# A change to a kernel

A Trainium2 kernel in raw Bass. Each change is traced through the code before it is run; then its result is given, and at the end why.

## The inputs

From the reference program:

~~~python
D_MODEL = 1024
BATCH = 1
SEQ = 512
DEPTH = 1
CTX_LEN = 256
GRID_W = 64
EPS = 1e-6
CHUNK = 128
A_GROUPS = 8
A_WIDTH = 1024
A_GROUP_DIM = A_WIDTH // A_GROUPS
N_HEADS = 16
N_KV_HEADS = 4
HEAD_DIM = 64
B_WIDTH = N_HEADS * HEAD_DIM
KV_WIDTH = N_KV_HEADS * HEAD_DIM
WINDOW = 128
BLOCK = 128
ROPE_BASE = 10000.0
N_EXPERTS = 16
CAPACITY_FACTOR = 2
D_EXPERT = 2048
OFF_U = 0
OFF_VA = OFF_U + A_WIDTH
OFF_Q = OFF_VA + A_WIDTH
OFF_K = OFF_Q + B_WIDTH
OFF_VB = OFF_K + KV_WIDTH
OFF_GATE = OFF_VB + KV_WIDTH
IN_COLS = OFF_GATE + 2 * D_MODEL
N_META = 16
N_DIR = 2
RWKV_HEADS = 8
RWKV_WIDTH = RWKV_HEADS * HEAD_DIM
DECAY_LORA = 64
ICL_LORA = 64
GATE_LORA = 160
LNX_EPS = 64e-5
ATTN_Q_HEADS = 8
ATTN_KV_HEADS = 2
ATTN_GROUP = ATTN_Q_HEADS // ATTN_KV_HEADS
ATTN_Q_WIDTH = ATTN_Q_HEADS * HEAD_DIM
ATTN_KV_WIDTH = ATTN_KV_HEADS * HEAD_DIM
Q_BLOCK = 128
ROPE_THETA = 10000.0
AXIS_DIM = HEAD_DIM // 2
AXIS_FREQS = AXIS_DIM // 2
D_FF = 4 * D_MODEL
NORM_EPS = 1e-6
def setup_inputs(seed=0):
    out = dict(first_inputs(seed))
    for name, value in second_inputs(seed + 1).items():
        if name != "x":
            out[name + "_2"] = value
    for name, value in third_inputs(seed + 2).items():
        if name != "x":
            out[name + "_3"] = value
    return out
def setup_inputs(seed=0):
    import zlib
    import numpy as np
    out = dict(_drawn_inputs(seed))
    spreads = {}
    factors = {'norm1_g': 2.829,
     'b_merge_gate': 8.0,
     'gmlp_ln_g': 4.497,
     'gmlp_ln_b': 8.0,
     'b_spatial': 8.0,
     'attn_sink': 64.0,
     'norm2_g': 3.139,
     'k_norm_g_2': 2.892,
     'pre_norm_3': 8.0,
     'post_norm_3': 8.0,
     'even_conv_b_3': 64.0,
     'ret_gn_3': 200.0,
     'q_a_norm_3': 8.0,
     'kv_a_norm_3': 8.0}
    for name, (base, spread) in spreads.items():
        noise = np.random.default_rng([zlib.crc32(name.encode()), seed]).standard_normal(out[name].shape)
        drawn = base * np.exp(spread * noise) if base else spread * noise
        out[name] = __import__('jax').numpy.asarray(drawn.astype(out[name].dtype))
    for name, factor in factors.items():
        out[name] = (out[name] * factor).astype(out[name].dtype)
    return out
~~~

## The kernel

This version passes the check below. Parts that the changes do not touch are left out, as marked.

~~~python
from contextlib import ExitStack, contextmanager
import numpy as np
import concourse.bass as bass
from concourse import mybir
ALU = mybir.AluOpType
ACT = mybir.ActivationFunctionType
AX = mybir.AxisListType
F32 = mybir.dt.float32
I32 = mybir.dt.int32
P = 128
D = 1024
KC = D // P
# ... lines 13 to 16 left out
SLOTS = 4
SLOT_COLS = 512
# ... lines 19 to 22 left out
LB = 64
NBLK = 9
# ... lines 25 to 27 left out
    ident = np.eye(P)
# ... lines 29 to 31 left out
    for half, m in ((16, rot16), (32, rot32)):
# ... lines 33 to 54 left out
    before = np.where(a[None] >= a[:, None], 0, neg)
    after = np.where(a[None] <= a[:, None], 0, neg)
    return [*grid_tables(), ("window", np.concatenate([before, np.zeros((P, P)), after, np.zeros((P, CTX))], 1)),
            ("late", np.concatenate([before, np.zeros((P, P + CTX))], 1)), ("iota", np.tile(np.arange(1, CAP + 1), (P, 1)))]
def second_constants():
    p, f = np.arange(P)[:, None] % LB, np.arange(LB)[None]
    before = [p < f, p > f]
# ... lines 62 to 84 left out
    at, where = 0, {}
# ... lines 86 to 97 left out
        self.sem, self.base, self.sent = sem, 0, 0
    def add(self, by):
        self.sent += by
        return by
    def at(self, n):
        return self.base + n
# ... lines 104 to 106 left out
class Chain:
    def __init__(self, engine, count):
        self.engine, self.count = engine, count
    def __call__(self, ins):
        ins.then_inc(self.count.sem, self.count.add(1))
        self.engine.wait_ge(self.count.sem, self.count.at(self.count.sent))
# ... lines 113 to 128 left out
        self.psum = ctx.enter_context(nc.psum_tensor("banks", [P, BANKS * 512], F32))
        self.bank = [self.psum[:, 512 * i:512 * i + 512] for i in range(BANKS)]
# ... lines 131 to 140 left out
        self.dve_step, self.act_step, self.pool_step = count("dve_step"), count("act_step"), count("pool_step")
# ... lines 142 to 145 left out
        self.side = [{k: count(f"side{i}_{k}") for k in ("squared", "summed", "kept", "rooted", "inverse", "spread", "chunk", "shifted", "step")}
                     for i in range(6)]
# ... lines 148 to 165 left out
        self.tiles, self.named, self.issued, self.done = [], {}, 0, 0
# ... lines 167 to 175 left out
        at = self.pcols[name] + i
        return self.param[rows, at:at + 1]
    def use_params(self, which, at=0):
# ... lines 179 to 183 left out
    def plan(self, name, w, c0, c1, k0=0, k1=None, wide=SLOT_COLS):
# ... lines 185 to 209 left out
        self.slot, self.turn, self.before, last, turns = [], [], [], {}, [0] * slots
# ... lines 211 to 246 left out
    def __init__(self, core, jobs, banks=range(BANKS), before=(), lanes=(), loads=(), pool_too=False):
        self.pool_too, self.later = pool_too, 0
        self.core, self.banks, self.before, self.lanes, self.loads = core, list(banks), before, lanes, loads
        self.ready = {}
        self.emptied = {"act": core.read_act, "dve": core.read_dve}
        self.work, self.units, self.first = [], [], {}
        count, full, nb = {"act": 0, "dve": 0}, 0, len(self.banks)
# ... lines 254 to 272 left out
    def after(self, name, i, other, j, by=1):
# ... lines 274 to 276 left out
        sem = self.emptied[unit["by"]]
        engine.wait_ge(sem.sem, sem.at(unit["nth"]))
    def tensor(self, pe):
        core = self.core
        at = 0
# ... lines 282 to 305 left out
        core = self.core
# ... lines 307 to 312 left out
                                engine.wait_ge(core.group_full.sem, core.group_full.at(u["full"]))
# ... lines 314 to 326 left out
        for i, _ in enumerate(main):
# ... lines 328 to 330 left out
        for _, lane in lanes:
# ... lines 332 to 334 left out
        core = self.core
# ... lines 336 to 388 left out
def units_of(x, tokens, read, by="act", post=None, first=0):
# ... lines 390 to 403 left out
    def __init__(self, core, sems, x, kc, tokens, squares, out, gain, n, eps=1e-6, shift=None, square=None, post=None, banks=(0, 2, 6),
                 keep=None, root_at=32):
        self.parted = False
        self.core, self.s, self.x, self.kc, self.tokens, self.squares, self.out = core, core.side[sems], x, kc, tokens, squares, out
        self.gain, self.n, self.eps, self.shift, self.square, self.post = gain, n, eps, shift, square, post
        self.wide = min(4, kc) if kc != 3 else 2
        bank = lambda i: core.psum[:, 512 * i:]
# ... lines 411 to 414 left out
        sem = self.s["shifted" if self.shift else "chunk"]
# ... lines 416 to 426 left out
        core, s, mm, tokens = self.core, self.s, self.core.nc.tensor.matmul, self.tokens
# ... lines 428 to 438 left out
        pe.wait_ge(s["kept"].sem, s["kept"].at(1))
        for i, (t0, m) in enumerate(token_tiles(tokens)):
# ... lines 441 to 444 left out
        core, s, mm, tokens = self.core, self.s, self.core.nc.tensor.matmul, self.tokens
        if not self.parted:
            pe.wait_ge(s["inverse"].sem, s["inverse"].at(1))
        for i, (t0, m) in enumerate(token_tiles(tokens)):
# ... lines 449 to 453 left out
        core, s, nc, tokens = self.core, self.s, self.core.nc, self.tokens
# ... lines 455 to 460 left out
        nc.scalar.copy(self.keep[rows], self.part[rows]).then_inc(s["kept"].sem, s["kept"].add(1))
        yield
        act.wait_ge(s["summed"].sem, s["summed"].at(2))
        full, tail = tokens // P, tokens % P
        ins = root(core, self.root[:, 0:full], self.sums[:, 0:full], self.n, self.eps)
# ... lines 466 to 480 left out
        core, s, nc, tokens = self.core, self.s, self.core.nc, self.tokens
# ... lines 482 to 488 left out
        full, tail = tokens // P, tokens % P
        ins = nc.vector.reciprocal(self.root[:, 0:full], self.root[:, 0:full])
# ... lines 491 to 545 left out
    def __init__(self, core, sems, x, squares, gain_squared, gain, out, keeps, root, meta=None):
        self.core, self.s, self.x, self.squares, self.gain_squared, self.gain, self.out = core, core.side[sems], x, squares, gain_squared, gain, out
        self.keeps, self.meta = keeps, meta
        self.part, self.sums, self.second = core.bank[0:2], core.bank[2], core.bank[3]
        self.first, self.both, self.spread_meta = core.bank[5], core.bank[7], core.bank[6][:, SEQ - META:SEQ]
# ... lines 551 to 554 left out
        core, s, mm = self.core, self.s, self.core.nc.tensor.matmul
        ones, ident, first32 = core.c("common", "ones"), core.c("common", "ident"), core.c("common", "first32")
# ... lines 557 to 567 left out
        for i, kept in enumerate(("kept", "shifted")):
# ... lines 569 to 575 left out
        for to, r in ((self.both, self.r12), (self.first, self.r1)):
# ... lines 577 to 581 left out
        core, s, nc = self.core, self.s, self.core.nc
        act.wait_ge(s["summed"].sem, s["summed"].at(1))
        nc.scalar.copy(self.keeps[0], self.part[0]).then_inc(s["kept"].sem, s["kept"].add(1))
# ... lines 585 to 630 left out
        self.core, self.s, self.x, self.gain, self.out = core, core.side[sems], x, gain, out
# ... lines 632 to 636 left out
        core, s, mm, ident = self.core, self.s, self.core.nc.tensor.matmul, self.core.c("common", "ident")
# ... lines 638 to 650 left out
    def __init__(self, core, sems, x, chunks, tokens, squares, keep, sel, pick, per, n, eps, gain, out, banks, root, first=None,
                 after=None, scale=None, floor=None):
        self.after, self.scale, self.floor = after, scale, floor
        self.core, self.s, self.x, self.chunks, self.tokens, self.squares, self.keep = core, core.side[sems], x, chunks, tokens, squares, keep
        self.sel, self.pick, self.per, self.n, self.eps, self.gain, self.out, self.root = sel, pick, per, n, eps, gain, out, root
        self.groups = [range(c, min(c + 4, chunks)) for c in range(0, chunks, 4)]
        bank = lambda i: core.psum[:, 512 * i:]
# ... lines 658 to 662 left out
        core, s, mm, tokens, per = self.core, self.s, self.core.nc.tensor.matmul, self.tokens, self.per
        for i, cs in enumerate(self.groups):
            if i:
                pe.wait_ge(s["kept"].sem, s["kept"].at(i))
# ... lines 667 to 673 left out
            pe.wait_ge(s["kept"].sem, s["kept"].at(i + 1))
# ... lines 675 to 682 left out
        nb, ident = len(self.spread), core.c("common", "ident")
# ... lines 684 to 848 left out
    def read(eng, ps, ch, t0, t1):
        to = dst[0:ps.shape[0], ch, t0:t1]
        if eng == "act":
            return core.nc.scalar.copy(to, ps)
        return core.nc.vector.tensor_copy(to, ps)
# ... lines 854 to 870 left out
def attention(core, pairs, scale, rows, probs, dv, base=0, gate=None, rest=None):
# ... lines 872 to 880 left out
    TAIL, R = 1024, 1280
# ... lines 882 to 933 left out
                def product(h, b):
                    v, kp = heads[h][4][b]
                    at = 512 * h + b * P if b < 4 else TAIL + P * h
                    to = out[64 * h:64 * h + 64, 0:m] if one_pass else out[:, P * h:P * h + m]
                    return nc.tensor.matmul(to, v, (probs if b < 4 else rest)[i % 2][0:kp, at:at + m], start=b == 0, stop=b == len(heads[h][4]) - 1)
# ... lines 939 to 954 left out
            def take(i, h):
                m, heads = pairs[i][0], pairs[i][1]
                _, a, b, mask, _, sink = heads[h]
                st = stat[i % 2]
                if sink is not None:
                    nc.vector.tensor_copy(row[i % 2][h][0:m, b - base:b - base + 1], sink[0:m])
                dve.wait_ge(s_ready.sem, s_ready.at(2 * i + h + 1))
                if mask is None:
                    mask = core.zero[0:m].broadcast_to([m, b - a])
                nc.vector.tensor_tensor_reduce(out=row[i % 2][h][0:m, a - base:b - base], in0=score[h][0:m, a:b], in1=mask, scale=1.0,
                                               scalar=-3.0e38 if sink is None else sink[0:m], op0=ALU.add, op1=ALU.max,
                                               accum_out=st[0:m, 6 + h:7 + h]).then_inc(s_read.sem, s_read.add(1))
                dve.wait_ge(s_read.sem, s_read.at(s_read.sent))
                nc.vector.tensor_scalar(st[0:m, h:h + 1], st[0:m, 6 + h:7 + h], -scale, None, ALU.mult).then_inc(m_ready.sem, m_ready.add(1))
# ... lines 969 to 1328 left out
    def products(name, scratch, out, post=None, **how):
        return SevenProducts(core, name, halves_of_h, SEQ, in_spare, scratch, out, post, plain=False, sums_of=name, **how)
# ... lines 1331 to 1486 left out
    def square(self, act, p):
        s = self.s["squared"]
        pair = lambda t: t[:, 2 * p:2 * p + 2, :]
        return self.core.nc.scalar.activation(pair(self.squares), pair(self.x), ACT.Square).then_inc(s.sem, s.add(1))
# ... lines 1491 to 1579 left out
def experts(core, x, xtok, rank, aff, iota, gain, shift):
# ... lines 1581 to 1591 left out
    G, U, T, Y = core.bank[0:4]
# ... lines 1593 to 1770 left out
            def add(i):
                for ch in range(KC):
                    dve.wait_ge(moe["comb_full"].sem, moe["comb_full"].at(KC * i + ch + 1))
                    if i >= 1:
                        dve.wait_ge(moe["added"].sem, moe["added"].at(KC * (i - 1) + ch + 1))
                    nc.vector.scalar_tensor_tensor(out=x[:, ch, :], in0=CB[ch % 2][:, :], scalar=core.mod[:, 40 + ch, 0:1], in1=x[:, ch, :],
                                                   op0=ALU.mult, op1=ALU.add).then_inc(moe["added"].sem, moe["added"].add(1))
# ... lines 1778 to 1842 left out
class Gates(Side):
    def __init__(self, core, sems, z, weights, g, tokens, shifted):
        self.core, self.s, self.z, self.weights, self.g, self.tokens, self.shifted = core, core.side[sems], z, weights, g, tokens, shifted
# ... lines 1846 to 1857 left out
    def act(self, act):
# ... lines 1859 to 1864 left out
        for i, (c, a, b) in enumerate(self.units):
            act.wait_ge(s["summed"].sem, s["summed"].at(i + 1))
            nc.scalar.copy(self.g[:, c, a:b], self.core.bank[6 + i % 2][:, 0:b - a]).then_inc(s["chunk"].sem, s["chunk"].add(1))
# ... lines 1868 to 1871 left out
def second_block(core):
    nc, dram = core.nc, core.dram
    X, H, S2, S3, S4, S5, S6 = [s.rearrange("p (k t) -> p k t", k=KC) for s in core.slab]
# ... lines 1875 to 1879 left out
    raw, z = [S2, S3], [S4, S5]
# ... lines 1881 to 1919 left out
    flat = lambda t: Carve(t[:, :, :].rearrange("p k c -> p (k c)"))
    of_keys, of_receptances, of_values, fourth = flat(slot_of("rwkv_k")), flat(slot_of("rwkv_r")), flat(slot_of("rwkv_v")), flat(core.ring[SLOTS - 1])
    c = Carve(core.slabs[:, core.slab_cols:4 * core.slab_cols])
# ... lines 1923 to 1929 stand in the diff
    factors_of = lambda w, p, bank: Factors(core, w, p, lora, (S5[:, 4, :], S5[:, 5, :]), icl, S5[:, 6, :], S5[:, 7, :], goes_on, core.bank[bank])
    ahead_of_tiles = factors_of(pieces[0], 0, 4)
    def factor_inputs(what, engine):
# ... lines 1933 to 2008 left out
    sums_of_h = HalfSums(q2, core.dve_step, lambda dve: dve.wait_ge(again.s["chunk"].sem, again.s["chunk"].at(KC)))
# ... lines 2010 to 2043 left out
    raw = [pair_of(S2, 2 * i) for i in range(2)]
# ... lines 2045 to 2081 left out
class SevenProducts:
    ORDER = (4, 1, 6, 7, 2, 5, 3)
    READ = {4: "held", 1: "copied", 6: "u2", 7: "u3", 2: "out11", 5: "out22", 3: "out12"}
    def __init__(self, core, name, x, tokens, sums, scratch, out, post=None, by="act", ready=None, x_ready=None, plain=True, behind=None, sums_of=None,
# ... lines 2086 to 2095 left out
        for _, cw, group in core.named[name]:
# ... lines 2097 to 2099 left out
            for c in range(0, cw, 2 * wide):
                A = [[w[:, h * k:h * k + h, c + wide * i:c + wide * i + wide] for k in range(2)] for i in range(2)]
# ... lines 2102 to 2124 left out
    def follow(self, done, uses, banks):
# ... lines 2126 to 2136 left out
        totals.update(product=7 * new - finals, sums=0 if self.sums_of else 1, plain=4 * self.plain, plain_read=4 * self.plain, rows=self.count if self.post else 0,
                      scaled=new if self.scaled else 0)
# ... lines 2139 to 2159 left out
    def to(self, p, i, j):
        a, b = self.halves[j]
        if self.rows:
            return self.out(p)[:, a // P:b // P, 2 * P * i:2 * P * i + 2 * P]
        return self.out(p)[:, i, a:b]
    def product(self, bank, a, b):
        mm, h = self.core.nc.tensor.matmul, self.h
        if self.rows:
            for t in range(2):
                for k in range(h):
                    last = mm(bank[:, t, :], b[:, k, t * P:(t + 1) * P], a[:, k, :], start=k == 0, stop=k == h - 1)
            return last
        for k in range(h):
            last = mm(bank, a[:, k, :], b[:, k, :], start=k == 0, stop=k == h - 1)
        return last
# ... lines 2175 to 2283 left out
    def dve(self, dve):
# ... lines 2285 to 2294 left out
        for p in range(self.plain, self.count):
            A, nth = self.pairs[p][3], p - self.plain + 1
# ... lines 2297 to 2342 left out
class DeepProducts:
    def __init__(self, core, name, x, tokens, out, T3, T2, T4, T4_last, scratch, up):
# ... lines 2345 to 2347 left out
        of = lambda t, j, k: x[:, 16 * t + 8 * k:16 * t + 8 * k + 8, self.halves[j][0]:self.halves[j][1]]
# ... lines 2349 to 2355 left out
        for q, (_, _, group) in enumerate(core.named[name]):
            for t, (tile, _, _, _) in enumerate(group):
                w = core.deep_tile(tile, 16)
                A = [[w[:, 8 * k:8 * k + 8, P * i:P * i + P] for k in range(2)] for i in range(2)]
# ... lines 2360 to 2376 left out
    def pe(self, pe, before):
# ... lines 2378 to 2380 left out
        for i, (q, t, tile, A) in enumerate(self.tiles):
# ... lines 2382 to 2385 left out
            for at, which in enumerate(self.order(i)):
# ... lines 2387 to 2401 left out
                else:
                    last.then_inc(s["product"].sem, s["product"].add(1))
                yield
    def act(self, act):
# ... lines 2406 to 2410 left out
        for q in range(4):
            act.wait_ge(s["read"].sem, s["read"].at(7 * q + 7))
            nc.scalar.activation(self.squares[:, 2 * q:2 * q + 2, :], self.out[:, 2 * q:2 * q + 2, :], ACT.Square)
    def dve(self, dve):
# ... lines 2415 to 2419 left out
        def third(i):
            _, _, tile, A = self.tiles[i]
# ... lines 2422 to 2443 left out
        for i, (q, t, tile, A) in enumerate(self.tiles):
            X = lambda a, b: self.out[:, 2 * q + a, self.halves[b][0]:self.halves[b][1]]
# ... lines 2446 to 2448 left out
            for at, which in enumerate(self.order(i)):
# ... lines 2450 to 2462 left out
                if t:
                    if which == 4:
                        done(add(X(1, 0), P_(4)), "read")
                    if which == 1:
                        done(nc.vector.tensor_copy(s1, P_(1)), "read")
                        dve.wait_ge(s["read"].sem, s["read"].at(7 * q + 2))
                        add(X(0, 0), s1)
                    if which == 6:
                        done(tt(u2, P_(6), s1, ALU.add), "read")
                        dve.wait_ge(s["read"].sem, s["read"].at(7 * q + 3))
                        add(X(0, 1), u2)
                    if which == 7:
                        done(tt(u3, P_(7), u2, ALU.add), "read")
                        dve.wait_ge(s["read"].sem, s["read"].at(7 * q + 4))
# ... lines 2477 to 2501 left out
class RwkvStream:
    def __init__(self, core, i, square, early, late):
        self.AB = core.psum[:, 1024 * i:1024 * i + 1024].rearrange("p (b c) -> p b c", b=2)
        self.flat = core.psum[:, 1024 * i:1024 * i + 1024]
        self.to_act, self.to_dve, self.act_read, self.dve_read, self.dve_step, self.scaled, self.masked = core.tile[i]
        units = lambda t: t.rearrange("p (u t) -> p u t", u=4)
# ... lines 2508 to 2520 stand in the diff
        m = {name: homes[name](size) for name, size in sizes.items()}
        self.AR, self.BK = (m[n].rearrange("p (d j t) -> p d j t", d=2, j=2) for n in ("AR", "BK"))
        self.G, self.Hs = (m[n].rearrange("p (d b c) -> p d b c", d=2, c=64) for n in ("G", "H"))
        self.Rhat, self.Vp = m["Rhat"].rearrange("p (d t) -> p d t", d=2), m["Vp"]
        self.PC = m["PC"].rearrange("p (d b) -> p d b", d=2)
class RwkvPiece:
    def __init__(self, core, m, slot, S4, S5, S6):
        self.core, self.m = core, m
        self.AR, self.BK, self.G, self.Hs, self.Rhat, self.Vp, self.PC = slot.AR, slot.BK, slot.G, slot.Hs, slot.Rhat, slot.Vp, slot.PC
        self.r, self.k, self.v, self.minus_kk = S4[:, m, :], S4[:, 4 + m, :], S5[:, m, :], S6[:, 4 + m, :]
# ... lines 2531 to 2539 stand in the diff
        self.start, self.jobs, self.tiles = list(free), [[] for _ in free], []
        whole = lambda p: [[(p, t * P, 2, 0)] for t in range(4)]
# ... lines 2542 to 2567 left out
PRE_STEPS = 15
class Factors(Side):
# ... lines 2570 to 2601 left out
    def act(self, act):
# ... lines 2603 to 2627 left out
        nc.scalar.activation(w.BK[:, :, 0, 0:T], w.AR[:, :, 1, 0:T], ACT.Exp, scale=-DECAY_SCALE).then_inc(r["taken"].sem, r["taken"].add(1))
# ... lines 2629 to 2631 left out
        nc.scalar.activation(w.AR[:, :, 1, 0:T], w.AR[:, :, 1, 0:T], ACT.Exp, scale=DECAY_SCALE).then_inc(r["powers"].sem, r["powers"].add(1))
# ... lines 2633 to 2635 left out
        nc.scalar.copy(w.Vp[:, 0:T], w.v).then_inc(r["values"].sem, r["values"].add(1))
# ... lines 2637 to 2647 left out
    def dve(self, dve):
# ... lines 2649 to 2692 left out
        tt(w.BK[:, :, 0, 0:T], w.BK[:, :, 0, 0:T], icl[:, :, 0:T], ALU.mult).then_inc(r["ready"].sem, r["ready"].add(1))
# ... lines 2694 to 2698 left out
        dve.wait_ge(r["values"].sem, r["values"].at(p + 1))
# ... lines 2700 to 2704 left out
def recurrence(core, pieces, streams, factors, ahead):
    nc, ident, eye64 = core.nc, core.c("common", "ident"), core.c("common", "eye64")
    head = core.c("common", "head")
    T, L, LAST = TOK2, len(LEVELS), NBLK - 1
    halves = splits_of(T)
    masks = lambda n: core.c("second", n).rearrange("p (d t) -> p d t", d=2)
    strict, upto = masks("strict"), masks("upto")
    level = {b: masks(f"level{b}") for b in (1, 2, 4, 8, 16, 32)}
    half = [slice(0, 64), slice(64, P)]
    home = lambda u, c: half[c]
    away = lambda u, c: half[1 - c] if u else half[c]
    by_unit = lambda t: t.rearrange("p (h d) t -> p h d t", h=2)
    of = lambda mask, W: mask[0:W].unsqueeze(1).broadcast_to([W, 2, 2, 64])
    blocks = lambda t: t.rearrange("p (b l) -> p b l", l=LB)
    last_piece = lambda parts: max(p for p, _, _, _ in parts)
    def tokens_of(parts, c):
        for p, t0, n, c0 in parts:
            if c0 <= c < c0 + n:
                return pieces[p], slice(t0 + LB * (c - c0), t0 + LB * (c - c0) + LB)
    scan_bank = core.bank[6]
    r = core.rwkv
    plan = RwkvPlan(len(pieces), len(streams))
    pre_at, scan_at = [], []
    for p in range(len(pieces)):
        if p:
            pre_at.append(max(pre_at[-1] + PRE_STEPS if p >= 2 else 0, plan.done[p - 2] + 1 if p >= 2 else 0))
        scan_at.append(max(plan.done[p] + 1, scan_at[-1] + LAST if p else 0))
    def tiles_done(engine, p):
        for st, n in zip(streams, plan.tiles[p]):
            if n == 0:
                continue
            engine.wait_ge(st.dve_read.sem, st.dve_read.at(DVE_READ * n))
            engine.wait_ge(st.act_read.sem, st.act_read.at(ACT_READ * n))
# ... lines 2738 to 2746 left out
    with core.stage() as block:
        @block.sync
        def _(sp):
            tiles_done(sp, 3)
            sp.wait_ge(r["states"].sem, r["states"].at(3 * LAST))
            ahead(sp)
        @block.tensor
        def _(pe):
            mm = nc.tensor.matmul
            def scan(p, w):
                for c in range(1, LAST + 1):
                    if c == 1:
                        tiles_done(pe, p)
                    if p or c > 1:
                        pe.wait_ge(r["states"].sem, r["states"].at(LAST * p + c - 1))
# ... lines 2762 to 2774 left out
            def tiles(st, start, jobs):
                yield from idle_until(0, start)
                for i, parts in enumerate(jobs):
# ... lines 2778 to 2794 stand in the diff
                                last = mm(st.flat[target(u, c), first + every * u:first + every * u + n], lhsT[source(u, c), u, :], rhs[source(u, c), u, :],
                                          start=True, stop=True)
                        return last
# ... lines 2798 to 2804 left out
                        return last
                    if last_piece(parts):
                        pe.wait_ge(r["ready"].sem, r["ready"].at(last_piece(parts)))
# ... lines 2808 to 2834 stand in the diff
                            last = crossing(192, 64, 64, st.X, st.DT, away, away)
# ... lines 2836 to 2873 stand in the diff
                    last.then_inc(st.to_dve.sem, st.to_dve.add(1))
                    yield
            run("pe", pe, tiles, scan)
        @block.scalar
        def _(act):
# ... lines 2879 to 2881 left out
            def tiles(st, start, jobs):
                yield from idle_until(0, start)
                for i, parts in enumerate(jobs):
# ... lines 2885 to 2911 stand in the diff
                        act.wait_ge(r["states"].sem, r["states"].at(LAST * (last_piece(parts) - 1)))
                    for p, t0, n, c in parts:
                        w, b = pieces[p], t0 // LB
# ... lines 2915 to 2924 left out
        def _(pool):
# ... lines 2926 to 2929 left out
            def tiles(st, start, jobs):
                yield from idle_until(0, start)
                for i, parts in enumerate(jobs):
                    W = P
                    yield
# ... lines 2935 to 2941 stand in the diff
                            ins = tt(st.BKc[:, :, d, LB * c:LB * (c + n)].rearrange("p j (b l) -> p j b l", l=LB),
                                     w.BK[:, d, :, t0:t0 + LB * n].rearrange("p j (b l) -> p j b l", l=LB),
                                     w.PC[:, d, b:b + n].unsqueeze(1).unsqueeze(3).broadcast_to([P, 2, n, LB]), ALU.mult)
                    ins.then_inc(st.scaled.sem, st.scaled.add(1))
                    yield
                    for l in range(L - 1):
                        pool.wait_ge(st.to_act.sem, st.to_act.at(TO_ACT * i + 2 + l))
                        tt(by_unit(st.M)[0:W], by_unit(st.raw)[0:W], of(level[LEVELS[l + 1]], W),
# ... lines 2950 to 2957 stand in the diff
            tt = nc.vector.tensor_tensor
            def scan(p, w):
                for c in range(1, LAST + 1):
                    dve.wait_ge(r["scan_full"].sem, r["scan_full"].at(LAST * p + c))
# ... lines 2962 to 2967 left out
                    ins.then_inc(r["states"].sem, r["states"].add(1))
                    yield
            def tiles(st, start, jobs):
                yield from idle_until(0, start)
                for i, parts in enumerate(jobs):
                    W, cs = P, range(2)
                    full = lambda k: dve.wait_ge(st.to_dve.sem, st.to_dve.at(TO_DVE * i + k))
                    x_done = lambda k: dve.wait_ge(st.to_act.sem, st.to_act.at(TO_ACT * i + k))
                    read = lambda ins: ins.then_inc(st.dve_read.sem, st.dve_read.add(1))
                    product = lambda j: st.AB[0:W, :, j * P:(j + 1) * P].rearrange("p h (d t) -> p h d t", d=2)
                    tile_step = Chain(dve, st.dve_step)
                    if i >= 1:
# ... lines 2980 to 2993 stand in the diff
                        n = 512 if l < L - 1 else 256
                        read(tt(st.both[:, 0:n], st.both[:, 0:n], st.flat[:, 192:192 + n], ALU.add))
# ... lines 2996 to 3015 stand in the diff
HALF_PI = float(np.pi / 2)
ROUNDER = 1.5 * 2.0 ** 23
# ... lines 3018 to 3047 left out
class Angles(Side):
    def __init__(self, core, sems, where, ang, loads):
        self.core, self.s, self.where, self.ang, self.loads = core, core.side[sems], where, ang, loads
# ... lines 3051 to 3091 left out
def third_block(core, out):
# ... lines 3093 to 3126 left out
    kept = Retention(core, lambda pe: v3.pair_done(pe, 1), qk[:, 0:4], qk[:, 4:8], v, R)
# ... lines 3128 to 3165 left out
    def added(y, squares, i):
        return Norm(core, 0, y, KC, SEQ, squares, y, lambda k: core.col("post", KC * i + k), D,
                    post=lambda k: nc.vector.tensor_tensor(x[:, k, :], x[:, k, :], y[:, k, :], ALU.add))
# ... lines 3169 to 3206 left out
    for j in range(4):
        for n in range(4):
            hi, t = (n + 1) * P, slice(n * P, (n + 1) * P)
            heads = []
            for h in range(2):
                rows, hd = slice(64 * h, 64 * h + 64), 2 * j + h
                products = [(qn[:, hd, t], kn[:, hd, 0:hi]), (qr[rows, j, t], kr[rows, 0, 0:hi])]
# ... lines 3214 to 3401 left out
~~~

## The check

Each version is built for the chip and then run in the instruction-level simulator with its race detector on. The run must end, and the outputs must be finite and agree with the reference within bounds. A version can fail by a data race, a semaphore race, a deadlock, NaN or inf, wrong values, a read of memory that it has not written, or a refusal by the build. The simulator fills memory that was never written with NaN and refuses most reads of bytes that still belong to an earlier tile. The race detector takes semaphore waits and drains, with what follows from them, as order. Queue order serves between TensorE's matmuls and transposes, except in the row-tile case below; on another engine it does not order a compute instruction's write after an earlier compute instruction's read, whatever the distance. It also counts as data races, when nothing orders them, two engines on one PSUM bank and 32-partition quadrant, reads included; two matmuls from different row tiles of one tiling mode into one bank and quadrant; and two Pool instructions in which different Q7 cores both read or both write the same 16 partitions, the cores being counted from each operand's start partition. A wait on an engine's compute instruction covers its earlier compute instructions. Most reads of SBUF or PSUM bytes last written under another tensor's name are refused, padding included.

## Change 1, to the kernel above

~~~diff
--- before.py
+++ after.py
@@ -1923,7 +1923,7 @@
     slots = [RwkvSlot({"AR": fourth, "H": fourth, "BK": of_keys, "Vp": of_keys, "PC": of_keys, "G": of_receptances, "Rhat": of_receptances}),
              RwkvSlot({n: c for n in ("AR", "BK", "G", "H", "Rhat", "Vp", "PC")})]
     homes = ((c, c, c), (of_values, of_keys, fourth), (of_values, of_receptances, of_receptances))
-    streams = [RwkvStream(core, i, square(2048), early(1152), late(512)) for i, (square, early, late) in enumerate(homes)]
+    streams = [RwkvStream(core, i, square(2048), early(896), late(512)) for i, (square, early, late) in enumerate(homes)]
     pieces = [RwkvPiece(core, m, slots[m % 2], S4, S5, S6) for m in range(4)]
     icl = core.work[:, 2 * RW:2 * RW + 2 * WIDE].rearrange("p (d t) -> p d t", d=2)
     goes_on = core.area[:, columns(second_constants())[1]:][:, 0:WIDE]
@@ -2508,13 +2508,18 @@
         take = Carve(square)
         self.both = take(512)
         self.DT, self.D = units(self.both[:, 0:256]), units(self.both[:, 256:512])
-        self.X, self.M, self.NT, self.raw = (units(take(256)) for _ in range(4))
-        self.AU = units(take(512))
+        self.X, self.M, self.NT = (units(take(256)) for _ in range(3))
+        self.kept = take(768)
+        self.raw, self.AU = units(self.kept[:, 0:256]), units(self.kept[:, 256:768])
+        self.RB_raw, self.RK_raw = units(self.kept[:, 256:512]), units(self.kept[:, 512:768])
+        self.RB, self.RK = self.D, self.M
+        self.BT = self.NT
+        self.RB_and_BT = square[:, 256:1792].rearrange("p (j x) -> p j x", j=2)
         take = Carve(early)
         self.AUin, self.VT = units(take(512)), take(P)
-        self.BT, self.KT = (take(256).rearrange("p (d c) -> p d c", d=2) for _ in range(2))
+        self.KT = take(256).rearrange("p (d c) -> p d c", d=2)
         self.BKc = late.rearrange("p (j d t) -> p j d t", j=2, d=2)
-        self.RB, self.RK = self.D, self.X
+        self.of_keys = self.AB[:, :, 192:448].rearrange("p x (j d t) -> p x j d t", j=2, d=2)
 class RwkvSlot:
     def __init__(self, homes):
         sizes = {"AR": 4 * WIDE, "BK": 4 * WIDE, "G": 2 * NBLK * 64, "H": 2 * NBLK * 64, "Rhat": 2 * WIDE, "Vp": WIDE, "PC": 2 * NBLK}
@@ -2531,9 +2536,9 @@
         self.Z = S4[:, m, :]
     def col(self, name):
         return self.core.col(name, self.m)
-TILE_STEPS = 14
+TILE_STEPS = 13
 LEVELS = (2, 4, 8, 16, 32)
-TO_ACT, TO_DVE, ACT_READ, DVE_READ = len(LEVELS) + 2, len(LEVELS) + 2, len(LEVELS) + 2, len(LEVELS) + 3
+TO_ACT, TO_DVE, ACT_READ, DVE_READ, MASKED = len(LEVELS) + 2, len(LEVELS) + 1, len(LEVELS) + 3, len(LEVELS) + 3, len(LEVELS)
 class RwkvPlan:
     def __init__(self, pieces, streams):
         free = list(range(streams))
@@ -2778,17 +2783,21 @@
                     W, cs = P, range(2)
                     act_read = lambda n: pe.wait_ge(st.act_read.sem, st.act_read.at(ACT_READ * i + n))
                     dve_read = lambda n: pe.wait_ge(st.dve_read.sem, st.dve_read.at(DVE_READ * i + n))
-                    def products(pairs_of, target=lambda u, c: half[c]):
-                        for j, lhsT, rhs in pairs_of:
-                            for d in range(2):
-                                for c in cs:
-                                    for h in range(2):
-                                        w, tok = tokens_of(parts, c)
-                                        side = {"a": w.AR[half[h], d, 0, tok], "r": w.AR[half[h], d, 1, tok],
-                                                "b": w.BK[half[h], d, 0, tok], "k": w.BK[half[h], d, 1, tok]}
-                                        last = mm(st.AB[target(2 * h + d, c), h, j * P + d * 64:j * P + d * 64 + 64], side[lhsT], side[rhs],
-                                                  start=True, stop=True)
+                    def products(j, lhsT, rhs, target=lambda u, c: half[c]):
+                        for d in range(2):
+                            for c in cs:
+                                for h in range(2):
+                                    w, tok = tokens_of(parts, c)
+                                    side = {"a": w.AR[half[h], d, 0, tok], "b": w.BK[half[h], d, 0, tok]}
+                                    last = mm(st.AB[target(2 * h + d, c), h, j * P + d * 64:j * P + d * 64 + 64], side[lhsT], side[rhs],
+                                              start=True, stop=True)
                         return last
+                    def with_both(of, to):
+                        for d in range(2):
+                            for c in cs:
+                                for h in range(2):
+                                    w, tok = tokens_of(parts, c)
+                                    mm(to(h, c, d), w.BK[half[h], d, of, tok], w.AR[half[h], d, :, tok], start=True, stop=True)
                     def crossing(first, every, n, lhsT, rhs, source, target):
                         for u in (1, 0, 2, 3):
                             for c in cs:
@@ -2808,27 +2817,19 @@
                     if i >= 1:
                         act_read(0)
                         dve_read(0)
-                    products(((1, "a", "b"), (0, "b", "a"), (2, "k", "a")))
-                    last = products(((3, "b", "a"),), away)
-                    last.then_inc(st.to_act.sem, st.to_act.add(1))
+                    products(2, "a", "b")
+                    with_both(0, lambda h, c, d: st.AB[half[c], h, 0:2 * P].rearrange("p (j d t) -> p j d t", j=2, d=2)[:, :, d, :])
+                    products(3, "b", "a", away).then_inc(st.to_act.sem, st.to_act.add(1))
                     yield
-                    if last_piece(parts):
-                        pe.wait_ge(r["values"].sem, r["values"].at(last_piece(parts)))
+                    act_read(1)
+                    with_both(1, lambda h, c, d: st.of_keys[half[c], h ^ c, :, d, :])
                     dve_read(1)
-                    if len(parts) == 1:
-                        p, t0, _, _ = parts[0]
-                        nc.tensor.transpose(st.flat[:, 2 * P:3 * P], pieces[p].Vp[:, t0:t0 + P], ident)
-                    else:
-                        for p, t0, _, c in parts:
-                            mm(st.flat[half[c], 2 * P:3 * P], pieces[p].Vp[:, t0:t0 + LB], ident, start=True, stop=True)
-                    for d, (a, b), to in ((0, (0, 64), home), (0, (64, P), lambda u, c: away(2, c)), (1, (0, P), lambda u, c: away(1, c))):
-                        for c in cs:
-                            w, tok = tokens_of(parts, c)
-                            mm(st.flat[to(0, c), d * P + a:d * P + b], w.AR[:, d, 0, tok], ident[:, a:b], start=True, stop=True)
-                    crossing(384, P, 64, st.M, st.D, home, away).then_inc(st.to_act.sem, st.to_act.add(1))
+                    crossing(448, 64, 64, st.M, st.D, home, away).then_inc(st.to_act.sem, st.to_act.add(1))
                     yield
                     for l in range(L):
-                        act_read(1 + l)
+                        act_read(2 + l)
+                        if l == 0:
+                            dve_read(2)
                         if l < L - 1:
                             last = both_updates()
                         else:
@@ -2836,38 +2837,54 @@
                         last.then_inc(st.to_dve.sem, st.to_dve.add(1))
                         yield
                         if l < L - 1:
-                            dve_read(2 + l)
-                            pe.wait_ge(st.masked.sem, st.masked.at((L - 1) * i + l + 1))
+                            dve_read(3 + l)
+                            pe.wait_ge(st.masked.sem, st.masked.at(MASKED * i + l + 1))
                             if l == 0:
+                                if last_piece(parts):
+                                    pe.wait_ge(r["values"].sem, r["values"].at(last_piece(parts)))
+                                if len(parts) == 1:
+                                    p, t0, _, _ = parts[0]
+                                    nc.tensor.transpose(st.flat[:, 2 * P:3 * P], pieces[p].Vp[:, t0:t0 + P], ident)
+                                else:
+                                    for p, t0, _, c in parts:
+                                        mm(st.flat[half[c], 2 * P:3 * P], pieces[p].Vp[:, t0:t0 + LB], ident, start=True, stop=True)
+                                for d, (a, b), to in ((0, (0, 64), home), (0, (64, P), lambda u, c: away(2, c)), (1, (0, P), lambda u, c: away(1, c))):
+                                    for c in cs:
+                                        w, tok = tokens_of(parts, c)
+                                        mm(st.flat[to(0, c), d * P + a:d * P + b], w.AR[:, d, 0, tok], ident[:, a:b], start=True, stop=True)
+                            if l == 1:
                                 for u in range(4):
                                     for c in cs:
-                                        mm(st.flat[away(u, c), 448 + P * u:512 + P * u], st.NT[half[c], u, :], st.VT[half[c], half[u // 2]],
+                                        mm(st.flat[away(u, c), 448 + P * u:512 + P * u], st.NT[half[c], u ^ 2 * c, :], st.VT[half[c], half[u // 2]],
                                            start=True, stop=True)
-                            if l in (1, 2):
-                                pe.wait_ge(st.scaled.sem, st.scaled.at(i + 1))
+                            if l in (2, 3):
+                                if l == 2:
+                                    pe.wait_ge(st.scaled.sem, st.scaled.at(2 * i + 1))
                                 for d in range(2):
-                                    nc.tensor.transpose(st.flat[:, P * d:P * d + P], st.BKc[:, l - 1, d, :], ident)
+                                    nc.tensor.transpose(st.flat[:, P * d:P * d + P], st.BKc[:, l - 2, d, :], ident)
                             crossing(384, P, 64, st.M, st.D, home, away).then_inc(st.to_act.sem, st.to_act.add(1))
                             yield
-                    dve_read(L + 1)
+                    dve_read(L + 2)
                     crossing(384, P, P, st.DT, st.AUin, away, home).then_inc(st.to_act.sem, st.to_act.add(1))
                     yield
-                    act_read(L + 1)
-                    products(((0, "b", "r"), (1, "k", "r"))).then_inc(st.to_dve.sem, st.to_dve.add(1))
-                    yield
-                    dve_read(L + 2)
-                    for k in range(12):
+                    act_read(L + 2)
+                    pe.wait_ge(st.masked.sem, st.masked.at(MASKED * (i + 1)))
+                    for d in range(2):
+                        for c in cs:
+                            for h in range(2):
+                                u = 2 * h + d
+                                to = st.AB[half[h], c, 0:384].rearrange("p (j x) -> p j x", j=2)[:, :, 64 * d:64 * d + 64]
+                                mm(to, st.AU[half[c], u, 0:64], st.RB_and_BT[half[c], :, 64 * u:64 * u + 64], start=True, stop=True)
+                    for k in range(8):
                         for c in cs:
                             for h in range(2):
                                 to = st.AB[half[h], c, :]
-                                A, U = (lambda d: st.AU[half[c], 2 * h + d, 0:64]), (lambda d: st.AU[half[c], 2 * h + d, 64:P])
-                                RB, RK = (lambda d: st.RB[half[c], 2 * h + d, :]), (lambda d: st.RK[half[c], 2 * h + d, :])
-                                BT, KT, V = (lambda d: st.BT[half[c], d, half[h]]), (lambda d: st.KT[half[c], d, half[h]]), st.VT[half[c], half[h]]
+                                U, RB = (lambda d: st.AU[half[c], 2 * h + d, 64:P]), (lambda d: st.RB[half[c], 2 * h + d, :])
+                                RK, BT = (lambda d: st.RK[half[c], 2 * (h ^ c) + d, :]), (lambda d: st.BT[half[c], 2 * h + d, :])
+                                KT, V = (lambda d: st.KT[half[c], d, half[h]]), st.VT[half[c], half[h]]
                                 at, lhsT, rhs, start, stop = (
-                                    (0, A(0), RB(0), True, True), (64, A(1), RB(1), True, True),
                                     (128, U(0), RB(0), True, False), (128, V, RK(0), False, False),
                                     (128, U(1), RB(1), False, False), (128, V, RK(1), False, True),
-                                    (192, A(0), BT(0), True, True), (256, A(1), BT(1), True, True),
                                     (320, BT(0), U(0), True, False), (320, KT(0), V, False, True),
                                     (384, BT(1), U(1), True, False), (384, KT(1), V, False, True))[k]
                                 last = mm(to[:, at:at + 64], lhsT, rhs, start=start, stop=stop)
@@ -2885,27 +2902,34 @@
                     W, cs = P, range(2)
                     full = lambda n: act.wait_ge(st.to_act.sem, st.to_act.at(TO_ACT * i + n))
                     read = lambda ins: ins.then_inc(st.act_read.sem, st.act_read.add(1))
+                    full(1)
+                    read(nc.scalar.copy(st.kept[:, 0:512].rearrange("p (j h x) -> p h j x", j=2, h=2),
+                                        st.AB[:, :, 0:256].rearrange("p h (j x) -> p h j x", j=2)))
                     yield
                     full(2)
                     crossed = st.flat[:, 384:384 + 4 * P].rearrange("p (u c) -> p u c", u=4)
-                    nc.scalar.copy(st.X, crossed[:, :, 0:64])
-                    nc.scalar.copy(by_unit(st.AUin)[:, :, :, 0:64], st.flat[:, 0:256].rearrange("p (d h c) -> p h d c", d=2, h=2))
-                    read(nc.scalar.copy(st.VT, st.flat[:, 256:384]))
+                    nc.scalar.copy(st.X, st.flat[:, 448:704].rearrange("p (u c) -> p u c", u=4))
+                    read(nc.scalar.copy(by_unit(st.RK_raw), st.of_keys[:, :, 1]))
                     yield
                     for l in range(1, L):
                         yield
                         full(2 + l)
                         ins = nc.scalar.copy(st.X, crossed[:, :, 0:64])
                         if l == 1:
+                            nc.scalar.copy(by_unit(st.AUin)[:, :, :, 0:64], st.flat[:, 0:256].rearrange("p (d h c) -> p h d c", d=2, h=2))
+                            ins = nc.scalar.copy(st.VT, st.flat[:, 256:384])
+                        if l == 2:
                             ins = nc.scalar.copy(st.AUin[:, :, 64:P], crossed[:, :, 64:P])
-                        if l in (2, 3):
-                            ins = nc.scalar.copy((st.BT, st.KT)[l - 2], st.flat[:, 0:256].rearrange("p (d c) -> p d c", d=2))
+                        if l == 3:
+                            ins = nc.scalar.copy(by_unit(st.BT), st.flat[:, 0:256].rearrange("p (d h c) -> p h d c", d=2, h=2))
+                        if l == 4:
+                            ins = nc.scalar.copy(st.KT, st.flat[:, 0:256].rearrange("p (d c) -> p d c", d=2))
                         read(ins)
                         yield
                     yield
                     full(L + 2)
+                    act.wait_ge(st.masked.sem, st.masked.at(MASKED * (i + 1)))
                     read(nc.scalar.copy(st.AU, crossed))
-                    yield
                     yield
                     act.wait_ge(st.dve_read.sem, st.dve_read.at(DVE_READ * (i + 1)))
                     if last_piece(parts) >= 2:
@@ -2935,7 +2959,7 @@
                     if last_piece(parts):
                         pool.wait_ge(r["ready"].sem, r["ready"].at(last_piece(parts)))
                     if i >= 1:
-                        pool.wait_ge(st.to_act.sem, st.to_act.at(TO_ACT * (i - 1) + 5))
+                        pool.wait_ge(st.to_act.sem, st.to_act.at(TO_ACT * (i - 1) + 6))
                     for p, t0, n, c in parts:
                         w, b = pieces[p], t0 // LB
                         for d in range(2):
@@ -2950,8 +2974,20 @@
                            ALU.mult).then_inc(st.masked.sem, st.masked.add(1))
                         yield
                         yield
-                    for _ in range(4):
-                        yield
+                    pool.wait_ge(st.to_act.sem, st.to_act.at(TO_ACT * i + L + 1))
+                    tt(by_unit(st.RB), by_unit(st.RB_raw), of(upto, W), ALU.mult)
+                    tt(by_unit(st.RK), by_unit(st.RK_raw), of(upto, W), ALU.mult).then_inc(st.masked.sem, st.masked.add(1))
+                    yield
+                    if last_piece(parts) >= 2:
+                        pool.wait_ge(r["states"].sem, r["states"].at(LAST * (last_piece(parts) - 1)))
+                    for p, t0, n, c in parts:
+                        w, b = pieces[p], t0 // LB
+                        for d in range(2):
+                            ins = tt(w.G[:, d, b:b + n, :], eye64.unsqueeze(1).broadcast_to([P, n, LB]),
+                                     w.PC[:, d, b:b + n].unsqueeze(2).broadcast_to([P, n, LB]), ALU.mult)
+                    ins.then_inc(st.scaled.sem, st.scaled.add(1))
+                    yield
+                    yield
             run("pool", pool, tiles, scan)
         @block.vector
         def _(dve):
@@ -2980,14 +3016,14 @@
                         dve.wait_ge(st.act_read.sem, st.act_read.at(ACT_READ * i))
                     x_done(1)
                     for d in range(2):
-                        tt(by_unit(st.D)[0:W, :, d, :], product(1)[:, :, d, :], level[1][0:W, 1 - d].unsqueeze(1).broadcast_to([W, 2, 64]), ALU.mult)
+                        tt(by_unit(st.D)[0:W, :, d, :], product(2)[:, :, d, :], level[1][0:W, 1 - d].unsqueeze(1).broadcast_to([W, 2, 64]), ALU.mult)
                     tile_step(tt(by_unit(st.DT)[0:W], product(3), of(level[1], W), ALU.mult))
                     tt(st.both[0:W].rearrange("p (u t) -> p u t", u=8), st.both[0:W].rearrange("p (u t) -> p u t", u=8),
                        eye64[0:W].unsqueeze(1).broadcast_to([W, 8, 64]), ALU.add)
-                    tt(by_unit(st.M)[0:W], product(0), of(level[2], W), ALU.mult)
-                    nc.vector.tensor_copy(by_unit(st.raw)[0:W], product(0))
-                    read(tt(by_unit(st.NT)[0:W], product(2), of(strict, W), ALU.mult))
+                    read(tt(by_unit(st.M)[0:W], product(0), of(level[2], W), ALU.mult))
                     yield
+                    x_done(2)
+                    read(tt(by_unit(st.NT), st.of_keys[:, :, 0], of(strict, W), ALU.mult))
                     yield
                     for l in range(L):
                         full(1 + l)
@@ -2996,20 +3032,15 @@
                         yield
                         yield
                     full(L + 1)
-                    tt(by_unit(st.RB)[0:W], product(0), of(upto, W), ALU.mult)
-                    read(tt(by_unit(st.RK)[0:W], product(1), of(upto, W), ALU.mult))
-                    yield
-                    full(L + 2)
+                    dve.wait_ge(st.scaled.sem, st.scaled.at(2 * (i + 1)))
                     for p, t0, n, c0 in parts:
                         w = pieces[p]
                         by_block = lambda a: a.rearrange("p d (c t) -> p d c t", c=n)
                         tt(by_block(w.Rhat[:, :, t0:t0 + LB * n]), st.AB[:, c0:c0 + n, 0:P].rearrange("p c (d t) -> p d c t", d=2),
                            by_block(w.AR[:, :, 1, t0:t0 + LB * n]), ALU.add)
-                        for c in range(c0, c0 + n):
-                            b = t0 // LB + c - c0
-                            for d in range(2):
-                                ins = nc.vector.scalar_tensor_tensor(out=w.G[:, d, b, :], in0=eye64, scalar=w.PC[:, d, b:b + 1],
-                                                                     in1=st.AB[:, c, 192 + 64 * d:256 + 64 * d], op0=ALU.mult, op1=ALU.add)
+                        b = t0 // LB
+                        of_blocks = w.G[:, :, b:b + n, :].rearrange("p d c t -> p c d t")
+                        ins = tt(of_blocks, st.AB[:, c0:c0 + n, 192:320].rearrange("p c (d t) -> p c d t", d=2), of_blocks, ALU.add)
                     read(ins)
                     yield
             run("dve", dve, tiles, scan)
~~~

### Trace

1. The hunks, in order.
 - Streams: `early` shrinks from 1152 to 896 columns.
 - `RwkvStream`: `kept` holds `raw`/`AU` and the aliases `RB_raw`/`RK_raw`; `RB = D`, `RK = M`, `BT = NT`; `RB_and_BT` and the PSUM view `of_keys` are new.
 - Constants: `TILE_STEPS` 13, `TO_DVE` 6, `ACT_READ` 8, `MASKED` 5.
 - PE: new `products` and `with_both`; values and A transposes move to l == 0, NT·VT to l == 1, key transposes to l == 2, 3; the final products are regrouped.
 - ACT: a new copy after `full(1)`, and RK_raw is copied after `full(2)`.
 - Pool: masks RB and RK, prefills G with diagonals, and increments `scaled` twice per tile.
 - DVE: product(2) replaces product(1) for D, NT comes from `of_keys`, and the final step adds onto G.

2. Does the SBUF carve fit? In `square`: both 0:512, X 512:768, M 768:1024, NT 1024:1280, kept 1280:2048. That ends exactly at 2048. `early` is 512 + 128 + 256 = 896, exact too.

3. Does `RB_and_BT` hit the right bytes? `square[:, 256:1792]` with j = 2 gives runs starting at 256 and 1024. These are D (= RB) and NT (= BT), and `64 * u` picks unit u in each. The view is right.

4. Semaphore counts for one tile, L = 5.
 - to_act: products 1, keys 2, l = 0..3 gives 6, AUin crossing 7. `TO_ACT` is 7.
 - to_dve: five updates and the final products, 6, matching `TO_DVE`.
 - act_read: kept 1, X/RK_raw 2, l = 1..4 gives 6, AU 7. The eighth must be the closing read in lines left out; the old version printed six for a constant of 7, so the same single closing read fits.
 - dve_read: M 1, NT 2, five levels 7, final 8, matching `DVE_READ`.
 - masked: four level masks and RB/RK, 5. scaled: 2 per tile, against `2 * i + 1` and `2 * (i + 1)`.
 - PE yields: 2 + 9 + 2 = 13. No count sticks.

5. PSUM at the first tile, i = 0. `product(j)` covers columns 128j to 128j + 128 of both banks of the stream. PE writes product(2), then the "b" pair into columns 0:256 by `with_both(0, ...)`, then product(3), and raises to_act to 1. Row tile h always goes to bank h here, so row tiles do not mix within a bank.

6. Who reads next? ACT: `full(1)`, then a copy of `st.AB[:, :, 0:256]`, incrementing act_read to 1. DVE: `x_done(1)`, then D from `product(2)`, DT from `product(3)` and M from `product(0)`, with dve_read raised only on the M instruction. Both engines wait only for to_act ≥ 1.

7. Are ACT and DVE apart by bank? The ACT copy covers both banks on all 128 partitions, and so does each DVE product. Nothing printed orders one against the other: ACT has no dve_read wait before this copy, and the DVE wait on `ACT_READ * i` concerns the previous tile only. The Trainium skill's PSUM page says ScalarE-read with VectorE-read on one bank and quadrant collides, even at disjoint columns. The check counts that as a data race. In the old code ACT's first read followed `full(2)`, and PE had waited for `dve_read(1)` before that increment, so the engines took turns.

8. What does PE do next? It runs `act_read(1)`, then `with_both(1, lambda h, c, d: st.of_keys[half[c], h ^ c, :, d, :])`, and only then `dve_read(1)`. `of_keys` is columns 192:448 of each bank. Product(2) is 256:384 and product(3) is 384:512. The matmuls therefore overwrite all of product(2) and half of product(3).

9. Could `act_read(1)` carry DVE's progress? Its increment comes from the ACT copy, whose only wait is to_act ≥ 1. DVE's reads of product(2) and product(3) are not among its predecessors. The DVE chain has two D ops, the DT op with a step wait, the eye addition and then M; ACT has one copy. PE can write while DVE still reads the same bytes. The wait that would cover this stands after the write. This is a second, stronger race, a write against a read.

10. The second step: after to_act = 2, ACT runs `nc.scalar.copy(st.X, st.flat[:, 448:704]...)` and copies `st.of_keys[:, :, 1]`, while DVE runs `x_done(2)` and reads `st.of_keys[:, :, 0]`. Again both engines touch both banks with no order between them, the same fault as in step 7.

11. Row tiles: `with_both(1)` sends row tile h to bank `h ^ c` at half c, which changes the tile for half 1. The preceding `act_read(1)` covers PE's earlier instructions, since ACT waited on to_act. In bank 0 half q then receives row tile q, and in bank 1 row tile 1 - q. `crossing(448, 64, 64, ...)` with home for u = 0 and away for the rest matches that. This part closes.

12. NT reuse: the last read of NT is the NT·VT matmul at l == 1, and BT is written by ACT after `full(5)` at its l == 3, which is past that matmul. `st.NT[half[c], u ^ 2 * c, :]` undoes the `h ^ c` swap.

13. RB/RK masks: Pool waits to_act ≥ 7i + 6, past the crossing that last reads M, and ACT copies AU over RB_raw/RK_raw only after masked reaches 5(i + 1). D's final PE reads precede that crossing. G is prefilled before `scaled` reaches 2(i + 1), for which DVE waits. These close.

14. Legality: the new operands on ACT and DVE carry at most one PSUM input, and Pool touches SBUF only. The `with_both` output is 128 columns within one bank. Nothing here gives the build a reason to refuse.

15. Weighing: counts and carving hold, so neither a hang nor a refusal is expected. The ACT/DVE bank clash after to_act = 1 lies on every tile's path, starting with the first. The PE write into product(2) before `dve_read(1)` follows at once. Wrong values could follow from it, but the race detector should meet the unordered accesses first. The forecast is a data race.

Verdict before the run: it fails with a data race (chance of passing: 4 in 100).

### Result

The version failed with a data race.

~~~text
PsumBankConflict: PSUM bank conflict (core 0): Activation READ(banks) and the earlier DVE READ(banks) both use PSUM bank 0, partitions 0-31, and nothing orders them: the earlier instruction is DVE instruction #1114 and engine Activation is only synchronized with DVE instructions through #1111.
Prior Instruction I-15246 : DVE TensorTensor out=[dt.float32@slabs_set+12882:[[29568, 128], [1, 256]]] in=[dt.float32@banks_set+384:[[4096, 128], [512, 2], [1, 128]], dt.float32@area_set+256:[[2560, 128], [0, 2], [1, 128]]] op=AluOpType.mult  update:S[of_this_stage20]++1
Current Instruction I-14358 : ACT TensorCopy wait:S[of_this_stage16]>=27 out=[dt.float32@slabs_set+14162:[[29568, 128], [128, 2], [256, 2], [1, 128]]] in=[dt.float32@banks_set:[[4096, 128], [512, 2], [1, 256]]]  update:S[of_this_stage18]++1
~~~

## Trying a fix

Step 7 found this fault: the ACT copy of `st.AB[:, :, 0:256]` meets DVE #1114, the DT read at `banks_set+384`, in bank 0, partitions 0-31, with DVE ordered only through #1111. ACT needs `dve_read` 1, which also cures step 9; step 10 needs `dve_read` 2.

~~~diff
--- before.py
+++ after.py
@@ -2904,4 +2904,5 @@
                     read = lambda ins: ins.then_inc(st.act_read.sem, st.act_read.add(1))
                     full(1)
+                    act.wait_ge(st.dve_read.sem, st.dve_read.at(DVE_READ * i + 1))
                     read(nc.scalar.copy(st.kept[:, 0:512].rearrange("p (j h x) -> p h j x", j=2, h=2),
                                         st.AB[:, :, 0:256].rearrange("p h (j x) -> p h j x", j=2)))
@@ -2909,4 +2910,5 @@
                     full(2)
                     crossed = st.flat[:, 384:384 + 4 * P].rearrange("p (u c) -> p u c", u=4)
+                    act.wait_ge(st.dve_read.sem, st.dve_read.at(DVE_READ * i + 2))
                     nc.scalar.copy(st.X, st.flat[:, 448:704].rearrange("p (u c) -> p u c", u=4))
                     read(nc.scalar.copy(by_unit(st.RK_raw), st.of_keys[:, :, 1]))
~~~

DVE raises `dve_read` after its D, DT and M reads, and again after NT, so both ACT copies follow them. PE's `act_read(1)` then carries DVE's first reads to the `of_keys` matmuls. No count changes. Neither DVE step waits for the ACT step that now follows it, and the closing ACT step already waits for DVE in this way, so a deadlock is unlikely. The main risk is a hidden fault in the regrouped later steps or a left-out line. Chance of passing: 82 in 100.

The patched version deadlocked.

~~~text
DeadlockException: Deadlock detected!
simulate(): machine quiescent with 10 timeline(s) still parked — deadlock:
  Core 0: DVE waits for ACT, ACT waits for PE, PE waits for DVE.
  Core 0: DVE is stuck at I-15595 (TensorTensor, kernel.py:3021): of_this_stage16 (Sem229) is 47 and must be >= 48. ACT I-16738 (Activation, kernel.py:2014) would add 1, but comes 233 instructions after I-14649, where ACT is stuck; 76 more instructions would add to it.
  Core 0: ACT is stuck at I-14649 (EventSemaphore, just before kernel.py:2907): of_this_stage16 (Sem229) is 47 and must be >= 48. PE I-11925 (Matmult, kernel.py:2792) would add 1, but comes 24 instructions after I-11901, where PE is stuck; 76 more instructions would add to it.
[cut]
~~~

### A second try, on top of the first

The PSUM conflict is gone; this hang was hidden behind it. DVE (I-15595, `x_done(1)`) and ACT (`full(1)`, before 2907) want Sem229 at 48; first-tile 27 plus 3 * `TO_ACT` makes it stream 0's fourth tile. PE's I-11901 stands just before that tile's 24 product matmuls, likely at the `ready` wait; the message is cut there. By the likely plan this is piece 2's first tile, starting at 3 * `TILE_STEPS`, while its factors start after `plan.done[0]`, in the second round. `TILE_STEPS` 14 to 13 takes three steps from the tile and two from the factors: one step of room is lost, so DVE queues the tile before its `ready`. The repair must restore that room. `tiles` has no pause between jobs, so each tile needs 14 steps on all four engines.

~~~diff
--- before.py
+++ after.py
@@ -2537,5 +2537,5 @@
     def col(self, name):
         return self.core.col(name, self.m)
-TILE_STEPS = 13
+TILE_STEPS = 14
 LEVELS = (2, 4, 8, 16, 32)
 TO_ACT, TO_DVE, ACT_READ, DVE_READ, MASKED = len(LEVELS) + 2, len(LEVELS) + 1, len(LEVELS) + 3, len(LEVELS) + 3, len(LEVELS)
@@ -2868,4 +2868,5 @@
                     crossing(384, P, P, st.DT, st.AUin, away, home).then_inc(st.to_act.sem, st.to_act.add(1))
                     yield
+                    yield
                     act_read(L + 2)
                     pe.wait_ge(st.masked.sem, st.masked.at(MASKED * (i + 1)))
@@ -2934,4 +2935,5 @@
                     read(nc.scalar.copy(st.AU, crossed))
                     yield
+                    yield
                     act.wait_ge(st.dve_read.sem, st.dve_read.at(DVE_READ * (i + 1)))
                     if last_piece(parts) >= 2:
@@ -2980,4 +2982,5 @@
                     tt(by_unit(st.RB), by_unit(st.RB_raw), of(upto, W), ALU.mult)
                     tt(by_unit(st.RK), by_unit(st.RK_raw), of(upto, W), ALU.mult).then_inc(st.masked.sem, st.masked.add(1))
+                    yield
                     yield
                     if last_piece(parts) >= 2:
@@ -3034,4 +3037,5 @@
                         yield
                         yield
+                    yield
                     full(L + 1)
                     dve.wait_ge(st.scaled.sem, st.scaled.at(2 * (i + 1)))
~~~

With 14 steps the plan has the tile starts of the passing version, so each piece's `ready` should again be queued before its first tile. PE, ACT, Pool and DVE each gain one idle step before their last work, and no semaphore count changes. The grouped products, masks and the G prefill stay. The risks are that the cut part named another wait, or that a later fault was hidden by the hang. Chance of passing: 80 in 100.

The patched version passed the check.

The run confirms the two ACT waits and, with 14 steps, the end of the hang; no chip ran the patched version. The waits cure the clash. The extra step gives up the change's 13-step tile. "each tile needs 14 steps on all four engines" is too strong: a later tile start or earlier factors could also restore room. That plan is a guess at left-out lines, and neither added wait was tested alone. That PE stood at the `ready` wait is inferred too: the message is cut, and `act_read(0)` and `dve_read(0)` stand between that wait and the tile's matmuls.

## Why change 1 failed

What decides the race is the check's rule, also in the Trainium skill's PSUM page: two engines on one bank and quadrant conflict, reads included, whatever the columns. Before the change ACT's first read followed `full(2)`, which PE raised only after `dve_read(1)`.

The second fault follows another rule: an engine works through its queue in order. If PE's wait at the head of a tile counts an increment that DVE queues behind its own wait on that tile's matmuls, neither can go on. Fourteen steps per tile likely kept each piece's `ready` ahead of that point; the plan's lines are left out.

A chip is exposed to the clash too, where the two reads overlap in time. The PSUM page measures ScalarE-read against VectorE-read at disjoint columns as raising `PSUM_COLLISION`, with mostly wrong data; this kernel was not run on one.

The trace in hindsight. The forecast of a data race was right, and steps 6 and 7 decided it. Step 15's claim that counts and carving leave no hang to expect is false: with the clash mended, the kernel deadlocked. Step 4 counted PE's 13 steps rightly, but did not compare the shorter tile with the plan of the factors, whose lines are left out.

Step 13 says that D's final PE reads precede the crossing that last reads M, but `crossing(384, P, 64, st.M, st.D, home, away)` reads D itself. Its conclusion stands, since the `to_act` increment for which Pool waits is on that crossing's last matmul. Step 4's eighth `act_read` rests on left-out lines.

Steps 8 and 9 named a second race. In the patched version `with_both(1, ...)` still stands before `dve_read(1)`, but `act_read(1)` now carries that order, because ACT waited for DVE first. Step 10's clash is closed by ACT's wait for the second `dve_read`. The first run stopped at the first pair, so it showed neither.

To carry over. When a PSUM read is added or moved earlier on one engine, list what every other engine does on that bank and quadrant after the same semaphore value, reads included; when a matmul is placed before a wait, check that the wait did not guard the bank and quadrants it writes; and when the steps of a tile change, check that each increment it waits for is still queued, on the engine that raises it, ahead of that engine's first wait on work that cannot run without it.
